# Mixer schedule rebalanced (S5 weights and tables, value transpose, input split), with the residual reload and branch merge broken into per-trip steps

A Trainium2 kernel in raw Bass, reviewed for correctness before it was run.

## The reference

~~~python
import math
import jax, jax.numpy as jnp
from jax import lax
import numpy as np
D_MODEL = 2048
BATCH = 1
SEQ = 256
DEPTH = 1
BW = D_MODEL // 4
N_BRANCH = 3
HG_HEADS = 4
HG_DIM = BW // HG_HEADS
HG_CHUNK = 16
S5_GROUP = 16
S5_GROUPS = BW // S5_GROUP
S5_STATE = 64
DT_MIN = 0.001
DT_MAX = 0.1
SB_HEADS = 4
SB_DIM = BW // SB_HEADS
SB_BLOCK = 128
D_FF = 256 * ((8 * D_MODEL // 3 + 255) // 256)
CONV_W = 3
EPS = 1e-6
IN_COLS = 8 * BW + N_BRANCH * D_MODEL
kernel_name = "hybrid_hgrn2_s5_stickbreak_block"
def rms_norm(x, g):
    xf = x.astype(jnp.float32)
    y = xf * lax.rsqrt(jnp.mean(xf * xf, axis=-1, keepdims=True) + EPS)
    return (y * g.astype(jnp.float32)).astype(x.dtype)
def hgrn2_mixer(q, f_logit, i_in, g, lb, norm_g):
    f32 = jnp.float32
    B_, L_, _ = q.shape
    nc = L_ // HG_CHUNK
    lb = lb.astype(f32)
    logf = jnp.logaddexp(jnp.log(lb), jnp.log1p(-lb) + jax.nn.log_sigmoid(f_logit.astype(f32)))
    k = -jnp.expm1(logf)
    def to_chunks(t):
        return t.astype(f32).reshape(B_, nc, HG_CHUNK, HG_HEADS, HG_DIM).transpose(1, 0, 3, 2, 4)
    qc, kc, vc, lfc = to_chunks(q), to_chunks(k), to_chunks(i_in), to_chunks(logf)
    causal = jnp.tril(jnp.ones((HG_CHUNK, HG_CHUNK), dtype=bool))
    def step(S, inp):
        qb, kb, vb, lfb = inp
        b = jnp.cumsum(lfb, axis=2)
        diff = b[:, :, :, None, :] - b[:, :, None, :, :]
        decay = jnp.exp(jnp.where(causal[:, :, None], diff, -jnp.inf))
        scores = jnp.einsum('bhtd,bhsd,bhtsd->bhts', qb, kb, decay)
        o = scores @ vb + jnp.einsum('bhtd,bhde->bhte', qb * jnp.exp(b), S)
        b_last = b[:, :, -1:, :]
        S_new = jnp.exp(b_last[:, :, 0, :, None]) * S + jnp.einsum(
            'bhsd,bhse->bhde', kb * jnp.exp(b_last - b), vb)
        return S_new, o
    S0 = jnp.zeros((B_, HG_HEADS, HG_DIM, HG_DIM), f32)
    _, o = lax.scan(step, S0, (qc, kc, vc, lfc))
    o = o.transpose(1, 0, 3, 2, 4).reshape(B_, L_, HG_HEADS, HG_DIM)
    o = o * lax.rsqrt(jnp.mean(o * o, axis=-1, keepdims=True) + EPS)
    o = o.reshape(B_, L_, BW) * norm_g.astype(f32) * jax.nn.silu(g.astype(f32))
    return o.astype(q.dtype)
def s5_mixer(u, a_re, a_im, b_re, b_im, c_re, c_im, d_skip, log_dt, w_glu):
    f32 = jnp.float32
    B_, L_, _ = u.shape
    uf = u.astype(f32)
    ug = uf.reshape(B_, L_, S5_GROUPS, S5_GROUP)
    dt = jnp.exp(log_dt.astype(f32))[:, None]
    lr, li = a_re.astype(f32), a_im.astype(f32)
    mag = jnp.exp(lr * dt)
    ab_re, ab_im = mag * jnp.cos(li * dt), mag * jnp.sin(li * dt)
    den = lr * lr + li * li
    nr, ni = ab_re - 1.0, ab_im
    z_re = (nr * lr + ni * li) / den
    z_im = (ni * lr - nr * li) / den
    br, bi = b_re.astype(f32), b_im.astype(f32)
    bb_re = z_re[..., None] * br - z_im[..., None] * bi
    bb_im = z_re[..., None] * bi + z_im[..., None] * br
    bu_re = jnp.einsum('gnc,blgc->blgn', bb_re, ug)
    bu_im = jnp.einsum('gnc,blgc->blgn', bb_im, ug)
    a_sc_re = jnp.broadcast_to(ab_re, bu_re.shape)
    a_sc_im = jnp.broadcast_to(ab_im, bu_im.shape)
    def combine(e1, e2):
        a1r, a1i, b1r, b1i = e1
        a2r, a2i, b2r, b2i = e2
        return (a2r * a1r - a2i * a1i, a2r * a1i + a2i * a1r,
                a2r * b1r - a2i * b1i + b2r, a2r * b1i + a2i * b1r + b2i)
    _, _, xs_re, xs_im = lax.associative_scan(combine, (a_sc_re, a_sc_im, bu_re, bu_im), axis=1)
    y = (jnp.einsum('gcn,blgn->blgc', c_re.astype(f32), xs_re)
         - jnp.einsum('gcn,blgn->blgc', c_im.astype(f32), xs_im))
    y = y.reshape(B_, L_, BW) + d_skip.astype(f32) * uf
    a = jax.nn.gelu(y)
    hg = a @ w_glu.astype(f32)
    out = hg[..., :BW] * jax.nn.sigmoid(hg[..., BW:])
    return out.astype(u.dtype)
def stick_breaking_mixer(q, k, v, q_g, k_g):
    f32 = jnp.float32
    B_, L_, _ = q.shape
    def heads(t):
        return t.astype(f32).reshape(B_, L_, SB_HEADS, SB_DIM).transpose(0, 2, 1, 3)
    qh = rms_norm(heads(q), q_g)
    kh = rms_norm(heads(k), k_g)
    vh = heads(v)
    nb = L_ // SB_BLOCK
    scale = SB_DIM ** -0.5
    outs = []
    for i in range(nb):
        n = i + 1
        qb = qh[:, :, i * SB_BLOCK:(i + 1) * SB_BLOCK]
        kb = kh[:, :, :n * SB_BLOCK].reshape(B_, SB_HEADS, n, SB_BLOCK, SB_DIM)
        vb = vh[:, :, :n * SB_BLOCK].reshape(B_, SB_HEADS, n, SB_BLOCK, SB_DIM)
        q_pos = i * SB_BLOCK + jnp.arange(SB_BLOCK)
        k_pos = jnp.arange(n * SB_BLOCK).reshape(n, SB_BLOCK)
        mask = k_pos[None] < q_pos[:, None, None]
        z = jnp.einsum('bhqd,bhnkd->bhqnk', qb, kb) * scale
        log_keep = jnp.where(mask, jax.nn.log_sigmoid(-z), 0.0)
        within = lax.cumsum(log_keep, axis=4, reverse=True) - log_keep
        blk_tot = jnp.sum(log_keep, axis=4)
        later = lax.cumsum(blk_tot, axis=3, reverse=True) - blk_tot
        w = jnp.where(mask, jnp.exp(jax.nn.log_sigmoid(z) + within + later[..., None]), 0.0)
        outs.append(jnp.einsum('bhqnk,bhnkd->bhqd', w, vb))
    o = jnp.concatenate(outs, axis=2)
    o = o.transpose(0, 2, 1, 3).reshape(B_, L_, BW)
    return o.astype(q.dtype)
def causal_depthwise_conv(u, w):
    return lax.conv_general_dilated(
        u, w[:, None, :].astype(u.dtype), window_strides=(1,), padding=[(CONV_W - 1, 0)],
        dimension_numbers=('NWC', 'WIO', 'NWC'), feature_group_count=u.shape[-1])
def setup_inputs(seed: int = 0) -> dict:
    key = jax.random.key(seed)
    ks = jax.random.split(key, 24)
    f32 = jnp.float32
    nrm = lambda k, shape, s: jax.random.normal(k, shape, f32) * s
    gain = lambda k, shape: 1.0 + 0.02 * jax.random.normal(k, shape, f32)
    return {
        "x": nrm(ks[0], (BATCH, SEQ, D_MODEL), 1.0),
        "w_in": nrm(ks[1], (DEPTH, D_MODEL, IN_COLS), D_MODEL ** -0.5),
        "norm_mix_g": gain(ks[2], (DEPTH, D_MODEL)),
        "hg_lb_logits": nrm(ks[3], (DEPTH, BW), 0.1),
        "hg_norm_g": gain(ks[4], (DEPTH, BW)),
        "s5_a_re": -0.5 + nrm(ks[5], (DEPTH, S5_GROUPS, S5_STATE), 0.01),
        "s5_a_im": math.pi * jnp.arange(S5_STATE, dtype=f32) + nrm(ks[6], (DEPTH, S5_GROUPS, S5_STATE), 0.01),
        "s5_b_re": nrm(ks[7], (DEPTH, S5_GROUPS, S5_STATE, S5_GROUP), (2 * S5_GROUP) ** -0.5),
        "s5_b_im": nrm(ks[8], (DEPTH, S5_GROUPS, S5_STATE, S5_GROUP), (2 * S5_GROUP) ** -0.5),
        "s5_c_re": nrm(ks[9], (DEPTH, S5_GROUPS, S5_GROUP, S5_STATE), (2 * S5_STATE) ** -0.5),
        "s5_c_im": nrm(ks[10], (DEPTH, S5_GROUPS, S5_GROUP, S5_STATE), (2 * S5_STATE) ** -0.5),
        "s5_d": nrm(ks[11], (DEPTH, BW), 1.0),
        "s5_log_dt": jax.random.uniform(ks[12], (DEPTH, S5_GROUPS), f32, math.log(DT_MIN), math.log(DT_MAX)),
        "s5_w_glu": nrm(ks[13], (DEPTH, BW, 2 * BW), BW ** -0.5),
        "sb_q_g": gain(ks[14], (DEPTH, SB_DIM)),
        "sb_k_g": gain(ks[15], (DEPTH, SB_DIM)),
        "w_branch": nrm(ks[16], (DEPTH, N_BRANCH, BW, D_MODEL), BW ** -0.5),
        "w_out": nrm(ks[17], (DEPTH, D_MODEL, D_MODEL), D_MODEL ** -0.5),
        "norm_ffn_g": gain(ks[18], (DEPTH, D_MODEL)),
        "w_up": nrm(ks[19], (DEPTH, D_MODEL, 2 * D_FF), D_MODEL ** -0.5),
        "conv_w": nrm(ks[20], (DEPTH, CONV_W, 2 * D_FF), CONV_W ** -0.5),
        "w_down": nrm(ks[21], (DEPTH, D_FF, D_MODEL), D_FF ** -0.5),
    }
def reference(x, w_in, norm_mix_g, hg_lb_logits, hg_norm_g, s5_a_re, s5_a_im, s5_b_re, s5_b_im,
              s5_c_re, s5_c_im, s5_d, s5_log_dt, s5_w_glu, sb_q_g, sb_k_g, w_branch, w_out,
              norm_ffn_g, w_up, conv_w, w_down):
    lb_all = jnp.cumsum(jax.nn.softmax(hg_lb_logits.astype(jnp.float32), axis=0), axis=0)
    lb_all = lb_all - lb_all[0:1]
    split_at = [BW * i for i in range(1, 9)]
    for l in range(DEPTH):
        h = rms_norm(x, norm_mix_g[l])
        proj = h @ w_in[l]
        hq, hf, hi, hg, su, sq, sk, sv, gates = jnp.split(proj, split_at, axis=-1)
        o_a = hgrn2_mixer(hq, hf, hi, hg, lb_all[l], hg_norm_g[l])
        o_b = s5_mixer(su, s5_a_re[l], s5_a_im[l], s5_b_re[l], s5_b_im[l], s5_c_re[l], s5_c_im[l],
                       s5_d[l], s5_log_dt[l], s5_w_glu[l])
        o_c = stick_breaking_mixer(sq, sk, sv, sb_q_g[l], sb_k_g[l])
        gate = jax.nn.sigmoid(gates)
        merged = (gate[..., :D_MODEL] * (o_a @ w_branch[l, 0])
                  + gate[..., D_MODEL:2 * D_MODEL] * (o_b @ w_branch[l, 1])
                  + gate[..., 2 * D_MODEL:] * (o_c @ w_branch[l, 2]))
        x = x + merged @ w_out[l]
        hf2 = rms_norm(x, norm_ffn_g[l])
        up = causal_depthwise_conv(hf2 @ w_up[l], conv_w[l])
        x = x + (jax.nn.silu(up[..., :D_FF]) * up[..., D_FF:]) @ w_down[l]
    return x
_drawn_inputs = setup_inputs
def setup_inputs(seed=0):
    import zlib
    import numpy as np
    out = dict(_drawn_inputs(seed))
    spreads = {}
    factors = {'norm_mix_g': 3.145,
     'hg_norm_g': 8.0,
     's5_a_re': 64.0,
     's5_a_im': 45.656,
     's5_b_re': 64.0,
     's5_b_im': 63.28,
     's5_c_re': 63.4,
     's5_c_im': 64.0,
     's5_log_dt': 46.64,
     'sb_q_g': 24.622,
     'sb_k_g': 26.676,
     'norm_ffn_g': 11.202}
    for name, (base, spread) in spreads.items():
        noise = np.random.default_rng([zlib.crc32(name.encode()), seed]).standard_normal(out[name].shape)
        drawn = base * np.exp(spread * noise) if base else spread * noise
        out[name] = __import__('jax').numpy.asarray(drawn.astype(out[name].dtype))
    for name, factor in factors.items():
        out[name] = (out[name] * factor).astype(out[name].dtype)
    return out
~~~

## The kernel before

This version passed the check below.

Parts that the change does not touch are left out, as marked.

~~~python
import math
from contextlib import ExitStack
import concourse.bass as bass
from concourse import mybir
F32 = mybir.dt.float32
F32R = mybir.dt.float32r
I32 = mybir.dt.int32
U8 = mybir.dt.uint8
ALU = mybir.AluOpType
ACT = mybir.ActivationFunctionType
P = 128
HALF = P // 2
D_MODEL = 2048
SEQ = 256
BW = D_MODEL // 4
HEADS = BW // P
D_FF = 256 * ((8 * D_MODEL // 3 + 255) // 256)
KT = D_MODEL // P
FT = D_FF // P
CT = BW // P
N_BRANCH = 3
S5_GROUPS, S5_STATE, S5_CH = 32, 64, 16
ST = S5_GROUPS * S5_STATE // P
EPS = 1e-6
LEVELS = 8
HG_F, HG_Q, HG_I, HG_G, S5_U, SB_Q, SB_K, SB_V = range(8)
RING = 4
PIECE = 8
BANKS = 4
DOWN_PIECES = [PIECE] * (FT // PIECE) + [FT % PIECE]
IN_TILES = 8 * CT + N_BRANCH * KT
NORM_T = 16
PLAIN_T = 2 * CT
GLU_TILES = 2 * CT
BR_TILES = N_BRANCH * KT
OUT_TILES = KT
UP_TILES = 2 * FT
DOWN_TILES = KT
GLU_T = NORM_T
BR_T = GLU_T + GLU_TILES
OUT_T = BR_T + BR_TILES
UP_T = OUT_T + OUT_TILES
DOWN_T = UP_T + UP_TILES
GLU_P = 2 * IN_TILES
BR_P = GLU_P + GLU_TILES // 2
OUT_P = BR_P + 2 * KT
UP_P = OUT_P + 2 * OUT_TILES
DOWN_P = UP_P + 2 * UP_TILES
assert all(x % RING == 0 for x in (GLU_P, BR_P, OUT_P, UP_P, DOWN_P, GLU_T, BR_T, OUT_T, UP_T, DOWN_T))
AT = {"norm1": 7, "s5_bT": 18, "hg_vT": 15, "hg_o": 30, "hg_ss": 31, "q_ss": 35, "k_ss": 35, "sb_vT": 36,
      "z0": 39, "z1": 39, "within0": 42, "within1": 42, "sb_o": 45}
AT.update({f"lev{k}": 12 + 2 * k for k in range(LEVELS + 1)})
STATES_AT = (43, 46, 51, 54, 59, 62, 67, 70)
AT.update({f"bu{k}": STATES_AT[k - k % 2] for k in range(8)})
AT.update({f"s5_y{c}": STATES_AT[2 * c + 1] + 4 for c in range(4)})
KINDS = (["norm1", "s5_bT"] + [f"lev{k}" for k in range(LEVELS + 1)] + ["hg_vT", "hg_o", "hg_ss", "q_ss", "k_ss", "sb_vT"]
         + ["z0", "within0", "z1", "within1", "sb_o"] + [f"bu{k}" for k in range(8)] + [f"s5_y{c}" for c in range(4)])
PRODUCTS = sorted(KINDS, key=lambda name: (AT[name], KINDS.index(name))) + ["norm2"]
M = {name: m for m, name in enumerate(PRODUCTS)}
TABLE_AT = [20, 24, 28, 55]
HEAD_PIECES = 2 * BANKS
HALF_PIECE = PIECE * P // 2
HEAD_LOADS = [("x", 0), ("w", 0, 0), ("x", 1), ("w", 1, 0), ("x", 2), ("w", 2, 0), ("x", 3), ("w", 3, 0),
              ("w", 0, 1), ("w", 1, 1), ("x", 4), ("x", 5), ("w", 2, 1), ("w", 3, 1), ("x", 6), ("x", 7)]
HEAD_SPLITS = [("x", 0), ("w", 0, 0), ("x", 1), ("x", 2), ("x", 3), ("w", 1, 0), ("x", 4), ("x", 5), ("w", 2, 0), ("x", 6), ("x", 7),
               ("w", 3, 0), ("w", 0, 1), ("w", 1, 1), ("x", 8), ("x", 9), ("x", 10), ("x", 11), ("w", 2, 1), ("w", 3, 1), ("p", 4),
               ("x", 12), ("x", 13), ("x", 14), ("x", 15)]
HEAD_STEPS = [(5, 6, 7), (8,), (9,), (10, 11)]
WARM = 13
MAGIC = 12582912.0
LN2 = math.log(2.0)
LN2_HI = 0.693359375
COARSE = 3072.0
TWO_PI = 6.283185307179586
TWO_PI_HI = 6.28125
BELOW_PI = 3.1415925
def layer(nc, xT, w_in, w_glu, w_br, w_out, w_up, w_down, norm_mix, norm_ffn, hg_gain, s5_small, s5_b, s5_c,
          s5_skip, sb_gain, conv, out):
    ctx = ExitStack()
    with ctx:
        def sb(name, shape, dt=F32, scope=None):
            return (scope or ctx).enter_context(nc.sbuf_tensor(name, shape, dt))
# ... lines 83 to 103 left out
        act = sb("act", [P, FT, 2, SEQ], F32R, late)
        x1 = sb("x1", [P, KT, SEQ], F32, late)
        h2 = sb("h2", [P, KT, 2, SEQ], F32R, late)
        sum_u = sb("sum_u", [P, 2, SEQ], F32, late)
# ... lines 108 to 119 left out
        s5_t = sb("s5_t", [P, 13, ST], F32, early)
        s5_bT = sb("s5_bT", [P, 2, CT, P], F32, early)
        s5_cT = sb("s5_cT", [P, 2, ST, 2, S5_CH], F32, early)
        time_f = sb("time_f", [P, SEQ], F32, early)
# ... lines 124 to 145 left out
        T = [tmp[:, i, :] for i in range(7)]
        T4 = [t.rearrange("p (c t) -> p c t", c=4) for t in T]
        T2 = [tmp[:, i, :].rearrange("p (s t) -> p s t", t=P) for i in range(7)]
        bank = [ctx.enter_context(nc.psum_tensor(f"bank{b}", [P, 512], F32)) for b in range(BANKS)]
        pair = [ctx.enter_context(nc.psum_tensor(f"pair{b}", [P, 1024], F32)) for b in range(2)]
# ... lines 151 to 153 left out
        def S(name):
            if name not in sems:
                sems[name] = ctx.enter_context(nc.semaphore(name))
# ... lines 157 to 173 left out
        def group_ready(eng, g):
            if CT * (g + 1) <= PLAIN_T:
                eng.wait_ge(S("group_scaled"), g + 1)
            elif CT * (g + 1) <= NORM_T:
                eng.wait_ge(tile_summed, CT * (g + 1))
            else:
                eng.wait_ge(tile_out, CT * (g + 1) - NORM_T)
        def wait_product(eng, name):
            eng.wait_ge(product_done, M[name] + 1)
        def taken(ins, name):
            return ins.then_inc(pair_taken[M[name] % 2], 1)
        def wait_taken(eng, name):
            eng.wait_ge(pair_taken[M[name] % 2], M[name] // 2 + 1)
        block = ctx.enter_context(nc.Block())
        @block.sync
        def _(sp):
# ... lines 190 to 195 left out
            def x_part(q):
                sp.dma_start(x_first[:, 2 * q:2 * q + 2, :], xT[:, 2 * q:2 * q + 2, :]).then_inc(S(f"x_part{q}"), 16)
            def w_half(p, q):
                w = slice(q * HALF_PIECE, (q + 1) * HALF_PIECE)
# ... lines 200 to 229 left out
            for j in range(BANKS):
                sp.wait_ge(S("y_ready"), last * BANKS + j + 1)
                sp.dma_start(out[last, :, j:j + 1, :], x1[:, last * BANKS + j:last * BANKS + j + 1, :]).then_inc(S("stored_last"), 16)
            sp.wait_ge(S("stored_last"), 16 * BANKS)
        @block.tensor
        def _(pe):
# ... lines 236 to 278 left out
            def bank_free(n):
                if not (isinstance(n, int) and n < BANKS):
                    pe.wait_ge(tile_summed, n - (BANKS - 1))
            def start_product(name):
                m = M[name]
# ... lines 284 to 296 left out
            def level(k):
# ... lines 298 to 304 left out
                else:
                    pe.wait_ge(S("hg_factors"), 2 * k)
                    W = T4[4 + k % 2]
# ... lines 308 to 318 left out
            def mixers(n):
# ... lines 320 to 343 left out
                for name, sem, src in (("hg_ss", None, T[1]), ("q_ss", "q_sq", T[0]), ("k_ss", "k_sq", T[1])):
                    if n == AT[name]:
                        if sem:
                            pe.wait_ge(S(sem), 1)
                        else:
                            wait_taken(pe, "hg_o")
                        fp32_product(name, [((0, P, c * 512, (c + 1) * 512), ones[:, :], src[:, c * 512:(c + 1) * 512], True, True)
                                            for c in range(2)])
# ... lines 352 to 373 left out
                if n == AT["sb_o"]:
                    pe.wait_ge(S("sb_w"), 4)
                    wait_taken(pe, "sb_vT")
                    v = group(HG_Q).rearrange("p c (b t) -> p (c b) t", b=2)
                    w = tmp[:, 0:2, :].rearrange("p a b -> p (a b)")
# ... lines 379 to 385 left out
                for c in range(CT):
                    if n == AT[f"bu{2 * c}"]:
                        if c == 0:
                            wait_taken(pe, "s5_bT")
                            group_ready(pe, S5_U)
                        outs_ = [start_product(f"bu{2 * c + e}") for e in range(2)]
# ... lines 392 to 502 left out
        HG_FF, HG_QQ, HG_II, HG_GG, UU, SQ, SK = (group(g) for g in (HG_F, HG_Q, HG_I, HG_G, S5_U, SB_Q, SB_K))
        NEAR = T[0][:, 512:1024].rearrange("p (s t) -> p s t", t=HALF)
        Z = tmp[:, 0:2, :].rearrange("p a b -> p (a b)")[:, 0:1536]
        LOG1P = tmp[:, 2:4, :].rearrange("p a b -> p (a b)")[:, 0:1536]
        SOFTP = tmp[:, 4:6, :].rearrange("p a b -> p (a b)")[:, 0:1536]
# ... lines 508 to 518 left out
        SIDX = {n: i for i, n in enumerate(("dt", "mag", "theta", "turns", "turns_lo", "r", "cos", "sin", "t1", "t2", "t3", "zr", "zi"))}
# ... lines 520 to 522 left out
        def _(act_e):
# ... lines 524 to 529 left out
            def copy_half(n, j, done, value):
                act_e.wait_ge(done, value)
                if not (isinstance(n, int) and n < 2):
                    act_e.wait_ge(tile_summed, n - 1)
                act_e.activation(half[j % 2][:, :], bank[j % BANKS][:, SEQ:2 * SEQ], ACT.Copy).then_inc(half_copied, 1)
            def run(name, out_, in_, func, **kw):
                link(act_e, act_e.activation(out_, in_, func, **kw), name)
            def rough_root(name, y, v):
                act_e.wait_ge(S(name + "_var"), 1)
                run(name + "_root", y, v, ACT.Ln)
# ... lines 540 to 550 left out
            def mixers(n):
# ... lines 552 to 556 left out
                if n == 18:
                    act_e.wait_ge(S("late_landed"), 16 * 9)
                    c_im = s5_cT[:, 1, :, :, :].rearrange("p s a c -> p (s a c)")
                    run("s5_cT_signed", c_im, c_im, ACT.Copy, scale=-1.0)
                if n == AT["norm1"] + 1:
                    rough_root("norm1", root[:, :], var[:, :])
                if n == AT["s5_bT"] + 1:
                    wait_product(act_e, "s5_bT")
                    taken(act_e.activation(s5_bT[:, :, :, :].rearrange("p r c s -> p (r c s)"), product("s5_bT")[:, :], ACT.Copy), "s5_bT")
                if n == AT["lev0"] - 2:
                    group_ready(act_e, HG_F)
# ... lines 568 to 574 left out
                for k in range(1, LEVELS + 1):
                    if n == AT[f"lev{k}"]:
# ... lines 577 to 583 left out
                        W = halves(T4[4 + k % 2], 2 ** (k - 1))
                        act_e.activation(W[1], halves(T4[1], 2 ** (k - 1))[1], ACT.Exp).then_inc(S("hg_decay"), 1)
                        act_e.activation(W[0], halves(T4[3], 2 ** (k - 1))[0], ACT.Exp).then_inc(S("hg_decay"), 1)
                if n == AT["lev6"] + 2:
                    wait_taken(act_e, "lev6")
                    act_e.wait_ge(S("hg_levels"), LEVELS - 1)
                    for j in range(2):
                        rows = slice(j * HALF, (j + 1) * HALF)
                        act_e.activation(T2[6][rows, :, j * HALF:(j + 1) * HALF], NEAR[rows, :, :], ACT.Copy).then_inc(S("hg_within"), 1)
                if n == AT["hg_vT"] + 1:
                    wait_product(act_e, "hg_vT")
                    taken(act_e.activation(flat(HG_FF), product("hg_vT")[:, :], ACT.Copy), "hg_vT")
                if n == AT["hg_o"] + 1:
                    wait_product(act_e, "hg_o")
                    run("hg_o_out", flat(HG_II), product("hg_o")[:, :], ACT.Copy)
                    taken(act_e.activation(T[1], product("hg_o")[:, :], ACT.Square), "hg_o")
                    group_ready(act_e, HG_G)
                    run("hg_sig", T[5], flat(HG_GG), ACT.Sigmoid)
                if n == AT["hg_ss"] + 2:
                    act_e.wait_ge(S("hg_var"), 1)
                    run("hg_root", T[3], T[2], ACT.Ln)
                if n == AT["hg_ss"] + 3:
                    run("hg_root", T[3], T[3], ACT.Exp, scale=-0.5)
                if n == AT["q_ss"]:
                    group_ready(act_e, SB_K)
                    wait_product(act_e, "hg_ss")
                    run("q_sq", T[0], flat(SQ), ACT.Square)
                    run("k_sq", T[1], flat(SK), ACT.Square)
                if n == AT["q_ss"] + 1:
                    rough_root("q", T[3], T[2])
                if n == AT["sb_vT"] + 1:
                    rough_root("k", T[6], T[5])
                    wait_product(act_e, "sb_vT")
                    taken(act_e.activation(flat(HG_QQ), product("sb_vT")[:, :], ACT.Copy), "sb_vT")
                if n == AT["z0"] + 1:
                    for hh in range(2):
                        wait_product(act_e, f"z{hh}")
                        taken(act_e.activation(Z[:, 768 * hh:768 * (hh + 1)], product(f"z{hh}")[:, 0:768], ACT.Copy), f"z{hh}")
                    for hh in range(2):
                        wait_taken(act_e, f"z{hh}")
                    run("sb_abs", LOG1P, Z, ACT.Abs)
                    run("sb_exp", LOG1P, LOG1P, ACT.Exp, scale=-1.0)
                    run("sb_ln", LOG1P, LOG1P, ACT.Ln, bias=1.0)
                if n == AT["within0"] + 1:
                    for hh in range(2):
                        wait_taken(act_e, f"within{hh}")
                    run("sb_wexp", Z, Z, ACT.Exp)
                if n == AT["sb_o"] + 1:
                    wait_product(act_e, "sb_o")
                    taken(act_e.activation(flat(HG_II), product("sb_o")[:, :], ACT.Copy), "sb_o")
                for g in range(4):
                    if n == TABLE_AT[g] + 3:
                        act_e.wait_ge(S("s5_phase"), 9 * (g + 1))
                        cos, sin = s5_tables(g)
                        run("s5_table", flat(sin), flat(cos), ACT.Sin, scale=6.283185)
                        run("s5_table", flat(cos), flat(cos), ACT.Abs)
                        run("s5_table", flat(cos), flat(cos), ACT.Sin, scale=-6.283185, bias=half_pi[:, 0:1])
                if n == AT["s5_y3"] + 2:
                    act_e.wait_ge(S("s5_y"), CT)
                    run("gelu_sq", T[0], flat(UU), ACT.Square)
                if n == AT["s5_y3"] + 3:
                    act_e.wait_ge(S("gelu_arg"), 2)
                    run("gelu_sig", T[0], T[0], ACT.Sigmoid, scale=1.5957691216057308)
                if n == AT["s5_y3"] + 4:
                    act_e.wait_ge(S("gelu"), 1)
                    run("glu_in_hi", glu_in[:, :, 0, :], UU, ACT.Copy)
                if n == AT["sb_o"] + 3:
                    act_e.wait_ge(S("hg_out"), HEADS)
                    wait_taken(act_e, "sb_o")
                    run("o_hi", o_hg[:, :, 0, :], HG_GG, ACT.Copy)
                    run("o_hi", o_sb[:, :, 0, :], HG_II, ACT.Copy)
                if 11 <= n < 15:
                    for k in range(4 * (n - 11), 4 * (n - 10)):
                        act_e.wait_ge(S("x_normed"), n - 10)
                        act_e.activation(a_in[:, k, 0, :], x_first[:, k, :], ACT.Copy, scale=gain_mix[:, k:k + 1]).then_inc(S("a_in_hi"), 1)
            act_e.dma_start(gain_mix[:, :], norm_mix).then_inc(S("gains_landed"), 16)
            act_e.wait_ge(S("ones"), 1)
            act_e.activation(root[:, 0:1], ones[:, 0:1], ACT.Copy)
            act_e.wait_ge(S("gains_landed"), 16)
            def a_raw_hi(c):
                act_e.wait_ge(S(f"x_part{c // 2}"), 16)
                act_e.activation(a_raw[:, c, 0, :], x_first[:, c, :], ACT.Copy, scale=gain_mix[:, c:c + 1]).then_inc(S("a_raw_hi"), 1)
            def w_half_hi(p, q):
                act_e.wait_ge(raw_landed[p] if q else S(f"w_half{p}"), 16)
                w = slice(q * HALF_PIECE, (q + 1) * HALF_PIECE)
                act_e.activation(w_hi[p][:, w], raw[p][:, w], ACT.Copy).then_inc(hi_ready if q else S("w_half_hi"), 1)
            def square(q):
# ... lines 671 to 692 left out
            def glu_gate(m):
                act_e.wait_ge(tile_summed, GLU_T + 2 * m + 2)
                act_e.activation(HG_QQ[:, m, :], HG_QQ[:, m, :], ACT.Sigmoid).then_inc(S("glu_sig"), 1)
            def glu_split(m):
# ... lines 697 to 709 left out
            def branches(i, last):
                for j in range(RING):
                    for b in range(3):
                        if b:
                            if last and j >= 2:
                                hi(0, RING, OUT_P + 2 * (j - 2) + b - 1)
                            else:
                                hi(i, 2 * RING, BR_P + 2 * (j + 2) + b - 1, PIECE if b == 1 else CT)
                    if not (isinstance(i, int) and i == 0 and j == 0):
                        merged_hi(i * RING + (j - 1), j - 1)
            branches(0, False)
# ... lines 721 to 724 left out
            def outs(i, last):
                for j in range(BANKS):
# ... lines 727 to 733 left out
                    t = i * BANKS + j
                    act_e.activation(h2[:, t, 0, :], x1[:, t, :], ACT.Copy, scale=gain_ffn[:, bass.ds(t, 1)]).then_inc(S("h2_hi"), 1)
            with act_e.Fori(0, OUT_TILES // BANKS - 1) as i:
                outs(i, False)
# ... lines 738 to 788 left out
        def _(ve):
# ... lines 790 to 798 left out
            def scaled_tile(n):
                ve.wait_ge(piece_used, 2 * n + 2)
                ve.tensor_tensor(proj(n), bank[n % BANKS][:, 0:SEQ], rstd[:, :], ALU.mult).then_inc(tile_summed, 1)
            def scale_group(g):
                ve.wait_ge(tile_summed, CT * (g + 1))
                ve.tensor_tensor(group(g), group(g), bc(rstd[:, :].unsqueeze(1), [P, CT, SEQ]), ALU.mult).then_inc(S("group_scaled"), 1)
            def add_halves(n, j, dest):
                ve.wait_ge(half_copied, n + 1 - halfless(n))
                ve.tensor_tensor(dest, bank[j % BANKS][:, 0:SEQ], half[j % 2][:, :], ALU.add).then_inc(tile_summed, 1)
            def tt(name, out_, a, b, op):
                link(ve, ve.tensor_tensor(out_, a, b, op), name)
# ... lines 810 to 859 left out
            def s5_input_gain():
# ... lines 861 to 876 left out
                tt(c, s5v("zi"), s5v("t1"), s5v("t3"), ALU.mult)
            def s5_input_weights(r):
                c = "s5_setup"
                ve.wait_ge(S("s5_b_landed"), 16)
# ... lines 881 to 887 left out
                for g in range(2):
                    rows = slice(64 * g, 64 * g + 64)
                    tt("s5_bb", out_[rows, r, :, g, :], b[rows, 2], b[rows, 3], ALU.add if r else ALU.subtract)
            def masks(step):
# ... lines 892 to 895 left out
                if step == 0:
                    ts("masks", eye[:, :], diff, 0.0, None, ALU.is_equal)
                    return
                if step == 1:
                    ts("masks", row, row, float(HALF), float(HALF), ALU.is_ge, ALU.mult)
# ... lines 901 to 908 left out
            def mixers(n):
# ... lines 910 to 927 left out
                    exp_reduce(s5v("zr"))
                if n == 6:
                    masks(1)
                    exp_poly()
                if n == 7:
                    masks(2)
                    exp_scale(s5v("mag"))
                if n == 12:
                    ve.wait_ge(S("late_landed"), 16 * 9)
                    s5_angle()
                if n == 15:
                    s5_input_gain()
                if n == 16 or n == 17:
                    s5_input_weights(n - 16)
                if n == AT["norm1"] + 1:
                    mean("norm1", var[:, :], SEQ)
                    ve.nop().then_inc(S("norm1_var"), 1)
                    token_norm("norm1")
                    scale_group(0)
                if n == 9:
                    scale_group(1)
                if n == 9 or n == 10:
                    for q in range(2 * (n - 9), 2 * (n - 8)):
                        x = x_first[:, 4 * q:4 * q + 4, :]
                        ve.tensor_tensor(x, x, bc(rstd[:, :].unsqueeze(1), [P, 4, SEQ]), ALU.mult).then_inc(S("x_normed"), 1)
                if n == AT["lev0"] - 1:
                    ve.wait_ge(S("hg_ln"), 1)
# ... lines 955 to 957 left out
                for k in range(1, LEVELS + 1):
                    if n == AT[f"lev{k}"]:
                        W = halves(T4[4 + k % 2], 2 ** (k - 1))
# ... lines 961 to 976 left out
                        if k == 0:
                            ins = ve.tensor_tensor(NEAR, ps, bc(eye_half[:, :].unsqueeze(1), full), ALU.mult)
                        elif k < LEVELS - 1:
                            ins = ve.copy_predicated(NEAR, bc(level_mask[:, k:k + 1, :], full), ps)
                        elif k < LEVELS:
                            ins = ve.tensor_copy(T2[6][0:HALF, :, HALF:P], ps[0:HALF, :, :])
                        else:
                            ins = ve.tensor_copy(T[0][:, 0:512], product("lev8")[:, 0:512])
                        taken(ins, f"lev{k}")
                        wait_taken(ve, f"lev{k}")
                        if k < LEVELS - 1:
                            ve.nop().then_inc(S("hg_levels"), 1)
                if 11 <= n < 15:
                    for k in range(4 * (n - 11), 4 * (n - 10)):
                        ve.wait_ge(S("a_in_hi"), k + 1)
                        ve.scalar_tensor_tensor(a_in[:, k, 1, :], x_first[:, k, :], gain_mix[:, k:k + 1], a_in[:, k, 0, :].bitcast(F32),
                                                ALU.mult, ALU.subtract).then_inc(S("a_in_lo"), 1)
                if n == AT["hg_ss"] + 1:
                    mean("hg_ss", T[2], 1024)
                    ve.nop().then_inc(S("hg_var"), 1)
                if n == AT["hg_ss"] + 3:
                    inverse_root("hg", T[2], T[3], T[4])
                if n == AT["hg_ss"] + 4:
                    ve.wait_ge(S("hg_sig"), 1)
                    tt("hg_norm", flat(HG_GG), flat(HG_GG), T[5], ALU.mult)
                    tt("hg_norm", flat(HG_II), flat(HG_II), T[3], ALU.mult)
                    for c in range(HEADS):
                        stt("hg_out", HG_GG[:, c, :], HG_II[:, c, :], gain_hg[:, c:c + 1], HG_GG[:, c, :], ALU.mult, ALU.mult)
                if n == AT["q_ss"] + 1:
                    mean("q_ss", T[2], 1024)
                    ve.nop().then_inc(S("q_var"), 1)
                    mean("k_ss", T[5], 1024)
                    ve.nop().then_inc(S("k_var"), 1)
                if n == AT["q_ss"] + 2:
                    inverse_root("q", T[2], T[3], T[4])
                    ts("sb_gain", gain_sb[:, 0:1], gain_sb[:, 0:1], P ** -0.5, None, ALU.mult)
                    stt("q_normed", flat(SQ), flat(SQ), gain_sb[:, 0:1], T[3], ALU.mult, ALU.mult)
                if n == AT["q_ss"] + 3:
                    inverse_root("k", T[5], T[6], T[4])
                    stt("k_normed", flat(SK), flat(SK), gain_sb[:, 1:2], T[6], ALU.mult, ALU.mult)
# ... lines 1017 to 1065 left out
                        tt("s5_unrot", y_im, y_im, cos, ALU.mult)
                        tt("s5_x", x_im, y_re, y_im, ALU.add)
                for c in range(CT):
                    if n == AT[f"s5_y{c}"] + 1:
                        wait_product(ve, f"s5_y{c}")
                        ins = ve.scalar_tensor_tensor(UU[:, c, :], UU[:, c, :], skip_s5[:, c:c + 1], product(f"s5_y{c}")[:, 0:SEQ],
                                                      ALU.mult, ALU.add)
                        taken(ins, f"s5_y{c}")
                        wait_taken(ve, f"s5_y{c}")
                        ve.nop().then_inc(S("s5_y"), 1)
                for g in range(4):
                    cos, sin = s5_tables(g)
                    if n == TABLE_AT[g]:
                        if g == 0:
                            ve.wait_ge(piece_used, 2 * NORM_T)
                        tt("s5_phase", cos, bc(time_f[:, :].unsqueeze(1), [P, 4, SEQ]),
                           bc(s5v("turns")[:, 4 * g:4 * g + 4].unsqueeze(2), [P, 4, SEQ]), ALU.mult)
                        ts("s5_phase", flat(sin), flat(cos), MAGIC, MAGIC, ALU.add, ALU.subtract)
                    if n == TABLE_AT[g] + 1:
                        tt("s5_phase", flat(cos), flat(cos), flat(sin), ALU.subtract)
                        for i in range(4):
                            s_ = 4 * g + i
                            issue(ve.scalar_tensor_tensor(cos[:, i, :], time_f[:, :], s5v("turns_lo")[:, s_:s_ + 1], cos[:, i, :],
                                                          ALU.mult, ALU.add), "s5_phase")
                    if n == TABLE_AT[g] + 2:
                        settle(ve, "s5_phase")
                        ts("s5_phase", flat(sin), flat(cos), MAGIC, MAGIC, ALU.add, ALU.subtract)
                        tt("s5_phase", flat(cos), flat(cos), flat(sin), ALU.subtract)
                if n == AT["s5_y3"] + 2:
                    ve.wait_ge(S("gelu_sq"), 1)
                    ts("gelu_arg", T[0], T[0], 0.044715, 1.0, ALU.mult, ALU.add)
                    tt("gelu_arg", T[0], T[0], flat(UU), ALU.mult)
                if n == AT["s5_y3"] + 3:
                    ve.wait_ge(S("gelu_sig"), 1)
                    tt("gelu", flat(UU), flat(UU), T[0], ALU.mult)
                if n == AT["s5_y3"] + 4:
                    ve.wait_ge(S("glu_in_hi"), 1)
# ... lines 1103 to 1111 left out
            def w_half_lo(p, q):
                ve.wait_ge(hi_ready if q else S("w_half_hi"), p + 1)
                w = slice(q * HALF_PIECE, (q + 1) * HALF_PIECE)
                ve.tensor_tensor(w_lo[p][:, w], raw[p][:, w], w_hi[p][:, w].bitcast(F32), ALU.subtract)\
                    .then_inc(lo_ready if q else S("w_half_lo"), 1)
# ... lines 1117 to 1153 left out
            def gate_product(i, j, b):
# ... lines 1155 to 1158 left out
                ve.tensor_tensor(gated[:, t % 6, :], bank[t % BANKS][:, 0:SEQ], gates[:, i * (3 * RING) + t, :], ALU.mult)\
                    .then_inc(tile_summed, 1)
            ve.wait_ge(tile_out, IN_TILES - NORM_T)
            def branches(i, last):
                first = isinstance(i, int) and i == 0
                for j in range(RING):
                    for b in range(3):
# ... lines 1166 to 1181 left out
            branches(KT // RING - 1, True)
            merged_lo(KT - 1, KT - 1)
            def outs(i, last):
                for j in range(BANKS):
                    for c in range(2):
                        if last and j >= 2:
                            lo(0, RING, UP_P + 2 * (j - 2) + c)
                        else:
                            lo(i, 2 * BANKS, OUT_P + 2 * (j + 2) + c)
                    t = i * BANKS + j
                    add_halves(i * BANKS + (OUT_T + j), j, convd[:, j, :])
                    ve.wait_ge(tile_summed, i * BANKS + (OUT_T + j + 1))
                    ve.wait_ge(S("x1_landed"), 16)
                    ve.tensor_tensor(x1[:, t, :], x1[:, t, :], convd[:, j, :], ALU.add).then_inc(S("x1_ready"), 1)
                    ve.wait_ge(S("h2_hi"), i * BANKS + (j + 1))
                    ve.scalar_tensor_tensor(h2[:, t, 1, :], x1[:, t, :], gain_ffn[:, bass.ds(t, 1)], h2[:, t, 0, :].bitcast(F32),
                                            ALU.mult, ALU.subtract).then_inc(S("h2_lo"), 1)
            with ve.Fori(0, OUT_TILES // BANKS - 1) as i:
                outs(i, False)
            outs(OUT_TILES // BANKS - 1, True)
            def conv(i, j):
                t = i * BANKS + j
                ve.wait_ge(S("tap2"), t + 1)
                c = convd[:, j % 4, :]
                ve.scalar_tensor_tensor(c, padded[:, j % 2, 1:SEQ + 1], taps[:, t, 1:2], c, ALU.mult, ALU.add).then_inc(S("tap1"), 1)
# ... lines 1207 to 1216 left out
            def ups(i, last):
                first = isinstance(i, int) and i == 0
                for j in range(BANKS):
                    pair_due = j % 2 == 1 and not (first and j < 3)
# ... lines 1221 to 1246 left out
            def downs(i, last):
                n_p = len(DOWN_PIECES)
                for j in range(BANKS):
                    for c in range(n_p):
                        p = j * n_p + RING + c
                        if not last or p < BANKS * n_p:
                            lo(i, BANKS * n_p, DOWN_P + p, DOWN_PIECES[p % n_p])
                    t = i * BANKS + j
                    if last and j == BANKS - 1:
                        ve.wait_ge(piece_used, DOWN_P + n_p * DOWN_TILES)
                        ve.tensor_tensor(x1[:, t, :], bank[j][:, 0:SEQ], x1[:, t, :], ALU.add).then_inc(S("y_ready"), 1)
                        continue
                    add_halves(i * BANKS + (DOWN_T + j), j, convd[:, j, :])
                    ve.wait_ge(tile_summed, i * BANKS + (DOWN_T + j + 1))
                    ve.tensor_tensor(x1[:, t, :], x1[:, t, :], convd[:, j, :], ALU.add).then_inc(S("y_ready"), 1)
            with ve.Fori(0, DOWN_TILES // BANKS - 1) as i:
                downs(i, False)
            downs(DOWN_TILES // BANKS - 1, True)
        @block.gpsimd
        def _(pool):
# ... lines 1267 to 1278 left out
            pool.wait_ge(S("x_sq_sum"), 5)
            link(pool, pool.memset(T2[6][HALF:P, :, 0:HALF], 0.0), "hg_zero")
            link(pool, pool.memset(s5_bb, 0.0), "s5_zero")
            pool.dma_start(s5_b_in[:, 0:2, :], s5_b).then_inc(S("s5_b_landed"), 16)
            for r in range(2):
                for g in range(2):
                    pool.dma_start(s5_cT[64 * g:64 * g + 64, r, :, g, :], s5_c[64 * g:64 * g + 64, r, :, :]).then_inc(S("late_landed"), 16)
            for dst, src in ((gain_ffn, norm_ffn), (gain_hg, hg_gain), (gain_sb, sb_gain), (skip_s5, s5_skip)):
                pool.dma_start(dst[:, :], src).then_inc(S("late_landed"), 16)
            pool.dma_start(taps[:, :, :], conv).then_inc(S("late_landed"), 16)
            pool.wait_ge(S("o_split"), 2)
            pool.wait_ge(S("o_s5_lo"), CT)
            pool.dma_start(x1[:, :, :], xT).then_inc(S("x1_landed"), 16)
            def merge(i):
                for j in range(RING):
                    u = i * RING + j
                    if not (isinstance(i, int) and i == 0 and j < 2):
                        pool.wait_ge(S("merged_lo"), i * RING + (j - 1))
                    m = merged[:, j % 2, :]
                    pool.wait_ge(tile_summed, i * (3 * RING) + (BR_T + 3 * j + 3))
                    pool.tensor_tensor(m, gated[:, (3 * j) % 6, :], gated[:, (3 * j + 1) % 6, :], ALU.add).then_inc(S("merged2"), 1)
                    pool.wait_ge(S("merged2"), u + 1)
                    pool.tensor_tensor(m, m, gated[:, (3 * j + 2) % 6, :], ALU.add).then_inc(S("merged"), 1)
            merge(0)
            with pool.Fori(1, KT // RING) as i:
                merge(i)
            pool.wait_ge(S("x1_ready"), 1)
            link(pool, pool.tensor_tensor(root[:, :], x1[:, 0, :], x1[:, 0, :], ALU.mult), "x1_sq_sum")
            with pool.Fori(1, KT) as i:
                pool.wait_ge(S("x1_ready"), i + 1)
                pool.tensor_tensor(silu[:, :], x1[:, i, :], x1[:, i, :], ALU.mult).then_inc(S("x1_sq"), 1)
                pool.wait_ge(S("x1_sq"), i)
                pool.tensor_tensor(root[:, :], root[:, :], silu[:, :], ALU.add).then_inc(S("x1_sq_sum"), 1)
                pool.wait_ge(S("x1_sq_sum"), i + 1)
            link(pool, pool.memset(padded[:, :, 0:2], 0.0), "pad_zero")
            pool.wait_ge(S("norm2_rstd"), 1)
            def up_scale(i):
                for j in range(2):
                    t = i * 2 + j
                    pool.wait_ge(tile_summed, i * 2 + (UP_T + j + 1))
                    if not isinstance(i, int):
                        pool.wait_ge(S("conv_done"), t - 1)
                    pool.tensor_tensor(padded[:, j, 2:], sum_u[:, j, :], rstd[:, :], ALU.mult).then_inc(S("up_scaled"), 1)
# ... lines 1322 to 1324 left out
            with pool.Fori(0, DOWN_TILES // BANKS - 1) as i:
                pool.wait_ge(S("y_ready"), i * BANKS + BANKS)
                pool.dma_start(out[i, :, :, :], x1[:, bass.ds(i * BANKS, BANKS), :]).then_inc(S("stored"), 16)
            pool.wait_ge(S("stored"), 16 * (DOWN_TILES // BANKS - 1))
def kernel(**inputs):
# ... lines 1330 to 1333 left out
    width = PIECE * P
    def tiles(w, cols):
        return w.reshape(-1, P, w.shape[1] // P, P).transpose(2, 1, 0, 3)[cols]
    def pieces(w, cols):
        t = tiles(w, cols)
        return np.ascontiguousarray(t.reshape(len(cols), P, 2, width).transpose(0, 2, 1, 3).reshape(-1, P, width))
    def columns(v):
        return np.ascontiguousarray(v.reshape(-1, P).T)
    order = [1, 0, 2, 3, 4, 5, 6, 7]
    in_cols = [CT * g + c for g in order for c in range(CT)]
    in_cols += [8 * CT + KT * b + j for j in range(KT) for b in (0, 2, 1)]
    up_cols = [h * FT + t for t in range(FT) for h in range(2)]
    glu = tiles(a["s5_w_glu"][0], [h * CT + c for c in range(CT) for h in range(2)])
    w_branch = np.stack([tiles(a["w_branch"][0, b], list(range(KT))) for b in (0, 2, 1)], 2)
    def states(v):
        v = v.reshape((ST, P) + v.shape[2:])
        return v.transpose((1, 0) + tuple(range(2, v.ndim)))
    arrays = {
        "xT": a["x"][0].reshape(SEQ, KT, P).transpose(2, 1, 0),
        "w_in": pieces(a["w_in"][0], in_cols),
        "w_glu": glu.reshape(CT, 2, P, CT * P).transpose(0, 2, 1, 3).reshape(CT, P, width),
        "w_br": w_branch.reshape(KT, P, N_BRANCH * CT * P),
        "w_out": pieces(a["w_out"][0], list(range(KT))),
        "w_up": pieces(a["w_up"][0], up_cols),
        "w_down": tiles(a["w_down"][0], list(range(KT))).reshape(KT, P, FT * P),
        "norm_mix": columns(a["norm_mix_g"][0]),
        "norm_ffn": columns(a["norm_ffn_g"][0]),
# ... lines 1361 to 1371 left out
    for name, v in arrays.items():
        arrays[name] = v = np.ascontiguousarray(v)
        args.append(nc.dram_tensor(name, v.shape, mybir.dt.from_np(v.dtype), kind="ExternalInput").ap())
    args.append(nc.dram_tensor("out", (KT // BANKS, P, BANKS, SEQ), F32, kind="ExternalOutput").ap())
# ... lines 1376 to 1380 left out
~~~

## The change

The change evens out the work that the engines do between projection tiles. The input split is spread over five steps instead of four. The S5 input weights, their transpose and the last phase table move to quieter steps, and the stick-breaking value transpose moves later. The residual input, reloaded into `x1` by one large DMA before the merge, is now fetched four tiles at a time at the head of each merge trip. The first merge addition starts as soon as two of the three gated products exist.

~~~diff
--- before.py
+++ after.py
@@ -46,9 +46,9 @@
 OUT_P = BR_P + 2 * KT
 UP_P = OUT_P + 2 * OUT_TILES
 DOWN_P = UP_P + 2 * UP_TILES
 assert all(x % RING == 0 for x in (GLU_P, BR_P, OUT_P, UP_P, DOWN_P, GLU_T, BR_T, OUT_T, UP_T, DOWN_T))
-AT = {"norm1": 7, "s5_bT": 18, "hg_vT": 15, "hg_o": 30, "hg_ss": 31, "q_ss": 35, "k_ss": 35, "sb_vT": 36,
+AT = {"norm1": 7, "s5_bT": 20, "hg_vT": 15, "hg_o": 30, "hg_ss": 31, "q_ss": 35, "k_ss": 35, "sb_vT": 38,
       "z0": 39, "z1": 39, "within0": 42, "within1": 42, "sb_o": 45}
 AT.update({f"lev{k}": 12 + 2 * k for k in range(LEVELS + 1)})
 STATES_AT = (43, 46, 51, 54, 59, 62, 67, 70)
 AT.update({f"bu{k}": STATES_AT[k - k % 2] for k in range(8)})
@@ -56,9 +56,9 @@
 KINDS = (["norm1", "s5_bT"] + [f"lev{k}" for k in range(LEVELS + 1)] + ["hg_vT", "hg_o", "hg_ss", "q_ss", "k_ss", "sb_vT"]
          + ["z0", "within0", "z1", "within1", "sb_o"] + [f"bu{k}" for k in range(8)] + [f"s5_y{c}" for c in range(4)])
 PRODUCTS = sorted(KINDS, key=lambda name: (AT[name], KINDS.index(name))) + ["norm2"]
 M = {name: m for m, name in enumerate(PRODUCTS)}
-TABLE_AT = [20, 24, 28, 55]
+TABLE_AT = [(20, 21, 22, 23), (24, 25, 26, 27), (28, 29, 30, 31), (50, 51, 58, 59)]
 HEAD_PIECES = 2 * BANKS
 HALF_PIECE = PIECE * P // 2
 HEAD_LOADS = [("x", 0), ("w", 0, 0), ("x", 1), ("w", 1, 0), ("x", 2), ("w", 2, 0), ("x", 3), ("w", 3, 0),
               ("w", 0, 1), ("w", 1, 1), ("x", 4), ("x", 5), ("w", 2, 1), ("w", 3, 1), ("x", 6), ("x", 7)]
@@ -66,8 +66,10 @@
                ("w", 3, 0), ("w", 0, 1), ("w", 1, 1), ("x", 8), ("x", 9), ("x", 10), ("x", 11), ("w", 2, 1), ("w", 3, 1), ("p", 4),
                ("x", 12), ("x", 13), ("x", 14), ("x", 15)]
 HEAD_STEPS = [(5, 6, 7), (8,), (9,), (10, 11)]
 WARM = 13
+def split_chunks(n):
+    return range(3 * (n - 11), KT if n == 15 else 3 * (n - 10))
 MAGIC = 12582912.0
 LN2 = math.log(2.0)
 LN2_HI = 0.693359375
 COARSE = 3072.0
@@ -610,10 +612,11 @@
                     run("q_sq", T[0], flat(SQ), ACT.Square)
                     run("k_sq", T[1], flat(SK), ACT.Square)
                 if n == AT["q_ss"] + 1:
                     rough_root("q", T[3], T[2])
+                if n == AT["k_ss"] + 2:
+                    rough_root("k", T[6], T[5])
                 if n == AT["sb_vT"] + 1:
-                    rough_root("k", T[6], T[5])
                     wait_product(act_e, "sb_vT")
                     taken(act_e.activation(flat(HG_QQ), product("sb_vT")[:, :], ACT.Copy), "sb_vT")
                 if n == AT["z0"] + 1:
                     for hh in range(2):
@@ -631,9 +634,9 @@
                 if n == AT["sb_o"] + 1:
                     wait_product(act_e, "sb_o")
                     taken(act_e.activation(flat(HG_II), product("sb_o")[:, :], ACT.Copy), "sb_o")
                 for g in range(4):
-                    if n == TABLE_AT[g] + 3:
+                    if n == TABLE_AT[g][3]:
                         act_e.wait_ge(S("s5_phase"), 9 * (g + 1))
                         cos, sin = s5_tables(g)
                         run("s5_table", flat(sin), flat(cos), ACT.Sin, scale=6.283185)
                         run("s5_table", flat(cos), flat(cos), ACT.Abs)
@@ -651,11 +654,11 @@
                     act_e.wait_ge(S("hg_out"), HEADS)
                     wait_taken(act_e, "sb_o")
                     run("o_hi", o_hg[:, :, 0, :], HG_GG, ACT.Copy)
                     run("o_hi", o_sb[:, :, 0, :], HG_II, ACT.Copy)
-                if 11 <= n < 15:
-                    for k in range(4 * (n - 11), 4 * (n - 10)):
-                        act_e.wait_ge(S("x_normed"), n - 10)
+                if 11 <= n < 16:
+                    for k in split_chunks(n):
+                        act_e.wait_ge(S("x_normed"), k // 4 + 1)
                         act_e.activation(a_in[:, k, 0, :], x_first[:, k, :], ACT.Copy, scale=gain_mix[:, k:k + 1]).then_inc(S("a_in_hi"), 1)
             act_e.dma_start(gain_mix[:, :], norm_mix).then_inc(S("gains_landed"), 16)
             act_e.wait_ge(S("ones"), 1)
             act_e.activation(root[:, 0:1], ones[:, 0:1], ACT.Copy)
@@ -936,10 +939,10 @@
                     ve.wait_ge(S("late_landed"), 16 * 9)
                     s5_angle()
                 if n == 15:
                     s5_input_gain()
-                if n == 16 or n == 17:
-                    s5_input_weights(n - 16)
+                if n == 17 or n == 19:
+                    s5_input_weights((n - 17) // 2)
                 if n == AT["norm1"] + 1:
                     mean("norm1", var[:, :], SEQ)
                     ve.nop().then_inc(S("norm1_var"), 1)
                     token_norm("norm1")
@@ -985,10 +988,10 @@
                         taken(ins, f"lev{k}")
                         wait_taken(ve, f"lev{k}")
                         if k < LEVELS - 1:
                             ve.nop().then_inc(S("hg_levels"), 1)
-                if 11 <= n < 15:
-                    for k in range(4 * (n - 11), 4 * (n - 10)):
+                if 11 <= n < 16:
+                    for k in split_chunks(n):
                         ve.wait_ge(S("a_in_hi"), k + 1)
                         ve.scalar_tensor_tensor(a_in[:, k, 1, :], x_first[:, k, :], gain_mix[:, k:k + 1], a_in[:, k, 0, :].bitcast(F32),
                                                 ALU.mult, ALU.subtract).then_inc(S("a_in_lo"), 1)
                 if n == AT["hg_ss"] + 1:
@@ -1074,21 +1077,21 @@
                         wait_taken(ve, f"s5_y{c}")
                         ve.nop().then_inc(S("s5_y"), 1)
                 for g in range(4):
                     cos, sin = s5_tables(g)
-                    if n == TABLE_AT[g]:
+                    if n == TABLE_AT[g][0]:
                         if g == 0:
                             ve.wait_ge(piece_used, 2 * NORM_T)
                         tt("s5_phase", cos, bc(time_f[:, :].unsqueeze(1), [P, 4, SEQ]),
                            bc(s5v("turns")[:, 4 * g:4 * g + 4].unsqueeze(2), [P, 4, SEQ]), ALU.mult)
                         ts("s5_phase", flat(sin), flat(cos), MAGIC, MAGIC, ALU.add, ALU.subtract)
-                    if n == TABLE_AT[g] + 1:
+                    if n == TABLE_AT[g][1]:
                         tt("s5_phase", flat(cos), flat(cos), flat(sin), ALU.subtract)
                         for i in range(4):
                             s_ = 4 * g + i
                             issue(ve.scalar_tensor_tensor(cos[:, i, :], time_f[:, :], s5v("turns_lo")[:, s_:s_ + 1], cos[:, i, :],
                                                           ALU.mult, ALU.add), "s5_phase")
-                    if n == TABLE_AT[g] + 2:
+                    if n == TABLE_AT[g][2]:
                         settle(ve, "s5_phase")
                         ts("s5_phase", flat(sin), flat(cos), MAGIC, MAGIC, ALU.add, ALU.subtract)
                         tt("s5_phase", flat(cos), flat(cos), flat(sin), ALU.subtract)
                 if n == AT["s5_y3"] + 2:
@@ -1190,9 +1193,9 @@
                             lo(i, 2 * BANKS, OUT_P + 2 * (j + 2) + c)
                     t = i * BANKS + j
                     add_halves(i * BANKS + (OUT_T + j), j, convd[:, j, :])
                     ve.wait_ge(tile_summed, i * BANKS + (OUT_T + j + 1))
-                    ve.wait_ge(S("x1_landed"), 16)
+                    ve.wait_ge(S("x1_landed"), i * 16 + 16)
                     ve.tensor_tensor(x1[:, t, :], x1[:, t, :], convd[:, j, :], ALU.add).then_inc(S("x1_ready"), 1)
                     ve.wait_ge(S("h2_hi"), i * BANKS + (j + 1))
                     ve.scalar_tensor_tensor(h2[:, t, 1, :], x1[:, t, :], gain_ffn[:, bass.ds(t, 1)], h2[:, t, 0, :].bitcast(F32),
                                             ALU.mult, ALU.subtract).then_inc(S("h2_lo"), 1)
@@ -1287,18 +1290,20 @@
                 pool.dma_start(dst[:, :], src).then_inc(S("late_landed"), 16)
             pool.dma_start(taps[:, :, :], conv).then_inc(S("late_landed"), 16)
             pool.wait_ge(S("o_split"), 2)
             pool.wait_ge(S("o_s5_lo"), CT)
-            pool.dma_start(x1[:, :, :], xT).then_inc(S("x1_landed"), 16)
             def merge(i):
+                tiles = slice(i * RING, (i + 1) * RING) if isinstance(i, int) else bass.ds(i * RING, RING)
+                pool.dma_start(x1[:, tiles, :], xT[:, tiles, :]).then_inc(S("x1_landed"), 16)
                 for j in range(RING):
                     u = i * RING + j
                     if not (isinstance(i, int) and i == 0 and j < 2):
                         pool.wait_ge(S("merged_lo"), i * RING + (j - 1))
                     m = merged[:, j % 2, :]
-                    pool.wait_ge(tile_summed, i * (3 * RING) + (BR_T + 3 * j + 3))
+                    pool.wait_ge(tile_summed, i * (3 * RING) + (BR_T + 3 * j + 2))
                     pool.tensor_tensor(m, gated[:, (3 * j) % 6, :], gated[:, (3 * j + 1) % 6, :], ALU.add).then_inc(S("merged2"), 1)
                     pool.wait_ge(S("merged2"), u + 1)
+                    pool.wait_ge(tile_summed, i * (3 * RING) + (BR_T + 3 * j + 3))
                     pool.tensor_tensor(m, m, gated[:, (3 * j + 2) % 6, :], ALU.add).then_inc(S("merged"), 1)
             merge(0)
             with pool.Fori(1, KT // RING) as i:
                 merge(i)
~~~

## The check

The check is the build for the chip, then a run in the instruction-level simulator with its race detector on. The run must end, and the outputs must be finite and agree with the reference within bounds. The ways it can end:

A. it passes
B. a data race: two accesses to the same memory (SBUF, PSUM or DRAM) that nothing orders, a PSUM bank conflict among them
C. a semaphore race: a wait that different increments can meet, or an increment or clear that is not ordered with a wait and can change what the wait sees
D. deadlock or hang: instructions wait on each other for ever, whether the build finds the cycle, the simulator stops, or the run times out
E. NaN or inf turns up in an output or on the way
F. wrong values: finite, but they differ from the reference by more than the check allows
G. a read of memory that was never written or still holds another tile's data, or an access out of bounds
H. the build refuses the kernel: no space, an operand or instruction that the hardware rules do not allow, or a check of the builder such as low-precision accumulation
I. the chip stops the program with an error

## The review, before the run

**Residual reload, `x1` and `x1_landed` (least trusted).**
- One DMA with one wait for 16 becomes four DMAs. Each is issued by `pool.dma_start(x1[:, tiles, :], xT[:, tiles, :]).then_inc(S("x1_landed"), 16)` at the head of `merge(0..3)`.
- VectorE waits `ve.wait_ge(S("x1_landed"), i * 16 + 16)`, that is 16, 32, 48, 64. The totals match: 4 × 16 = 64, and `RING == BANKS == 4`, so chunk i holds the tiles of `outs` trip i.
- The order is the problem. Between trips the pool waits on `merged_lo`, `tile_summed` and `merged2`, never on `x1_landed`. Nothing requires DMA i to have landed before DMA i+1 is issued.
- VectorE calls `merged_lo(KT - 1, KT - 1)` before `outs`, so all sixteen merges, and therefore all four issues, precede its first wait. At `wait_ge(..., 16)` up to 64 increments from four DMAs may be outstanding.
- A count of 16 can come wholly from chunk 3, or as four engine completions from each chunk. The latter does not prove that `x1[:, 0:4, :]` is written. The waits for 32 and 48 have the same weakness. Only 64 is conclusive.
- The Trainium skill's DMA page says that one queue does not order completions, and that two in-flight DMAs sharing a semaphore can satisfy a wait meant for the first. It asks for one semaphore per in-flight slot.
- The rest of the kernel follows that rule. `x_part{q}` and `w_half{p}` are separate, and `late_landed`, `stored` and `stored_last` are waited on only at their totals.
- In simulated time the data has probably landed long before, so values would be right. A detector that reasons about order should still object. If it treats one queue as FIFO, the code passes.

**Merge additions.** Tiles 3j and 3j+1 are complete at `BR_T + 3j + 2`, and the third is awaited at `+3` before its read. `merged2` still orders the in-place update of `m`. Safe.

**Input split.** `split_chunks` gives 0–2, 3–5, 6–8, 9–11, 12–15: sixteen chunks, each once, in order. `k // 4 + 1` is the right `x_normed` count, at most 4, and VectorE supplies 4. The last chunk is now at step 15, before tile 16, which is the first to need `a_in`. Step 15 needs no later product.

**Product order and pair slots.** `lev3` becomes product 5 and `s5_bT` product 6, with `lev4` still 7. `s5_bT` needs `lev2` taken, and `lev5` needs `s5_bT` taken by ScalarE at step 21. `PRODUCTS` is rebuilt from `AT`, so indices and parities follow. At step 20 `s5_bT` precedes `lev4`, as it preceded `lev3` at step 18.

**`sb_vT` at 38.** ScalarE takes it at 39, and `z1` at 39 reuses its pair slot. TensorE waits on the same step of ScalarE, as `q_ss` already does with `q_sq`. That ScalarE block needs only the product from step 38, so there is no cycle. The k root stays at step 37, before `inverse_root("k")` at 38. `HG_QQ` is overwritten later than before.

**S5 weights.** They run at steps 17 and 19, with r = 0 and 1, before the transpose at 20. The storage behind `s5_bb` and `s5_b_in` is not shown. Their longer lifetime is a small aliasing risk.

**Phase table 3.** The steps are 50, 51, 58, 59. Increments per group are 2 + 5 + 2 = 9, so `9 * (g + 1)` is 36 for the last. `settle` precedes the second rounding. The table is ready at 59 and first needed around 67. If its storage is table 0's, the last use belongs to state 1, which must finish for `s5_y0` at 50. State code also precedes table code within a VectorE step.

**Bounds, dtypes, numerics.** The dynamic slices cover tiles 0–15 exactly, and `bass.ds` on `x1` has precedent in the output store. The arithmetic is unchanged. The early-scope guard (`o_split`, `o_s5_lo`) still precedes every write of `x1`.

Chances: A 25%, B 8%, C 60%, D 3%, E 0.5%, F 1.5%, G 1%, H 1%, I 0%.

Forecast: C.

## The result

The version failed with a semaphore race.

~~~text
SemaphoreRace: DVE (I-10800) waits for semaphore $236 x1_landed >= 16, which can be met by Pool (I-10526) (incremented it to 16) and also by Pool (I-10562) (incremented it to 64): on hardware the wait may pass after either.
~~~

## The repair

A later version passed the same check. Against the failing version:

~~~diff
--- before.py
+++ after.py
@@ -1286,18 +1286,20 @@
             for r in range(2):
                 for g in range(2):
                     pool.dma_start(s5_cT[64 * g:64 * g + 64, r, :, g, :], s5_c[64 * g:64 * g + 64, r, :, :]).then_inc(S("late_landed"), 16)
             for dst, src in ((gain_ffn, norm_ffn), (gain_hg, hg_gain), (gain_sb, sb_gain), (skip_s5, s5_skip)):
                 pool.dma_start(dst[:, :], src).then_inc(S("late_landed"), 16)
             pool.dma_start(taps[:, :, :], conv).then_inc(S("late_landed"), 16)
             pool.wait_ge(S("o_split"), 2)
             pool.wait_ge(S("o_s5_lo"), CT)
             def merge(i):
+                if not isinstance(i, int):
+                    pool.wait_ge(S("x1_landed"), i * 16)
                 tiles = slice(i * RING, (i + 1) * RING) if isinstance(i, int) else bass.ds(i * RING, RING)
                 pool.dma_start(x1[:, tiles, :], xT[:, tiles, :]).then_inc(S("x1_landed"), 16)
                 for j in range(RING):
                     u = i * RING + j
                     if not (isinstance(i, int) and i == 0 and j < 2):
                         pool.wait_ge(S("merged_lo"), i * RING + (j - 1))
                     m = merged[:, j % 2, :]
                     pool.wait_ge(tile_summed, i * (3 * RING) + (BR_T + 3 * j + 2))
                     pool.tensor_tensor(m, gated[:, (3 * j) % 6, :], gated[:, (3 * j + 1) % 6, :], ALU.add).then_inc(S("merged2"), 1)
~~~

## Why

**The fault.** The change replaced one DMA into `x1` with one at the head of every merge trip:

`pool.dma_start(x1[:, tiles, :], xT[:, tiles, :]).then_inc(S("x1_landed"), 16)`

`merge(0)` runs once and `pool.Fori(1, KT // RING)` runs i = 1, 2, 3, since `KT` is 16 and `RING` is 4. So four DMAs raise one semaphore by 4 × 16 = 64 in all. VectorE was changed to count them off:

`ve.wait_ge(S("x1_landed"), i * 16 + 16)`

That asks for 16, 32, 48 and 64 on the four trips of `outs`, and takes each value to mean that chunk i has landed. This holds only if all the increments of one DMA land before any of the next one's, and nothing in the failing version makes them do so. Inside `merge` the pool waits on `merged_lo`, `tile_summed` and `merged2`, never on `x1_landed`. A later chunk can be issued, and some of its engine completions can land, while an earlier one is still in flight.

**The message.** The wait for `>= 16` is the one with i = 0. The tool names two increments that can meet it: `Pool (I-10526) (incremented it to 16)` and `Pool (I-10562) (incremented it to 64)`. The value 16 is the first of the four increments in that run and 64 is the fourth. Two instruction numbers fit the code, where one `dma_start` stands in `merge(0)` and the other in the loop body. With no order between them, any of the four could be the one that satisfies the first wait.

In the version before the change only one DMA raised `x1_landed`, so a wait for 16 had one possible cause.

**The repair.** It adds two lines before the DMA:

`if not isinstance(i, int):`
`pool.wait_ge(S("x1_landed"), i * 16)`

The guard skips `merge(0)`, whose i is a Python integer. In the loop the pool waits for 16, 32 and 48 before it issues chunks 1, 2 and 3. The count can now pass 16·i only after chunks 0 to i−1 have added their full increments. Increment number i+1 can come only from chunk i, so VectorE's unchanged waits have one meaning each.

This is a cure and does more than quiet the checker, because it orders the DMAs' completions. It adds no cycle: the pool waits only for DMAs that it issued itself one or more trips earlier, and those depend on nothing later. The cost is that at most one of these reloads is in flight. No timing is shown.

**Lines with no part in it.** The repair leaves all of these as they were, and the repaired version passed:
- the `AT` and `TABLE_AT` moves;
- `split_chunks`;
- the move of `rough_root("k", ...)`;
- the steps of `s5_input_weights`;
- the two `tile_summed` waits in `merge`.

VectorE's wait line is unchanged too, but it has a part: it is the wait that the message names, and it relies on the order that the repair supplies.

**What is not settled.** The message covers only the wait for 16. That the waits for 32 and 48 had the same weakness follows from the arithmetic, not from a report. No run shows whether the failing version's values would have been right. One semaphore for each chunk would also remove the ambiguity (not run).

## On a chip

The fault is real on a chip, though the window may be narrow. The Trainium skill's "DMA: Bandwidth & Descriptors" page says that DMAs of one queue are not ordered in completion, that each engine posts its own increment, and that two DMAs in flight on one semaphore were seen on trn2 to let a wait pass with stale data. Here VectorE could add into `x1` tiles not yet loaded, or have its sum overwritten by the late load; whether that would happen in practice is not shown, and chunk 0 is issued long before its first use.

## The review in hindsight

The review was right, in the letter and in the cause. The deciding step was to list what the pool waits on between trips and find "never on `x1_landed`". It then asked what a count of 16 can consist of when "up to 64 increments from four DMAs may be outstanding". The tool's pair of increments, to 16 and to 64, is that argument in one line.

It kept 25% for a pass, and noted "If it treats one queue as FIFO, the code passes". The page it cited a few lines earlier denies that order on the chip, but it does not say how the detector treats a queue, so that doubt was about the tool. The message shows that the detector did not take these DMAs as ordered.

The matching totals, 4 × 16 = 64, were rightly not taken as proof. They show that enough increments are made for each of these waits, not that each wait means what it is used for.

## What to carry to other kernels

When one DMA is split into several that raise the same semaphore, ask for each intermediate wait which DMAs can supply the count, not only whether the totals agree. An intermediate value names one transfer if some wait, direct or through another engine, makes sure that the earlier transfers have landed before the next is issued. Where no such wait is found, check whether the consumer waits for the total, or whether each transfer in flight has its own semaphore; the latter is what the skill's DMA page advises.
